# A change to a kernel

A Trainium2 kernel in raw Bass. Each change is traced through the code before it is run; then its result is given, and at the end why.

## The inputs

From the reference program:

~~~python
D_MODEL = 1024
BATCH = 1
SEQ = 256
DEPTH = 1
HEAD_DIM = 64
NSA_HEADS = 8
NSA_KV_GROUPS = 2
NSA_HPG = NSA_HEADS // NSA_KV_GROUPS
NSA_WIDTH = NSA_HEADS * HEAD_DIM
NSA_KV_COLS = NSA_KV_GROUPS * HEAD_DIM
FOX_HEADS = 8
FOX_WIDTH = FOX_HEADS * HEAD_DIM
CMP_BLOCK = 32
CMP_STRIDE = 16
CMP_HIDDEN = 256
SEL_BLOCK = 64
SEL_TOPN = 16
SEL_Q_BLOCK = 32
WINDOW = 512
Q_BLOCK = 128
N_EXPERTS = 32
TOP_K = 4
D_FF = D_MODEL
SWIGLU_LIMIT = 7.0
SWIGLU_ALPHA = 1.702
RMS_EPS = 1e-6
NEG_INF = -1e30
FORCED_SCORE = 1e9
S1 = NSA_WIDTH
S2 = S1 + 6 * NSA_KV_COLS
S3 = S2 + 3 * NSA_HEADS
S4 = S3 + 3 * FOX_WIDTH
S5 = S4 + FOX_HEADS
D_IN = S5 + 2 * D_MODEL
kernel_name = 'hybrid_nsa_fox_moe_block'
~~~

The reference program's inputs, by name, type and shape:

~~~text
x: float32 [1, 256, 1024]
g_attn: float32 [1, 1024]
w_in: float32 [1, 1024, 4896]
qn_nsa: float32 [1, 64]
kn_cmp: float32 [1, 64]
kn_sel: float32 [1, 64]
kn_win: float32 [1, 64]
pos_cmp_k: float32 [1, 32, 64]
w_ck1: float32 [1, 2048, 256]
b_ck1: float32 [1, 256]
w_ck2: float32 [1, 256, 64]
b_ck2: float32 [1, 64]
pos_cmp_v: float32 [1, 32, 64]
w_cv1: float32 [1, 2048, 256]
b_cv1: float32 [1, 256]
w_cv2: float32 [1, 256, 64]
b_cv2: float32 [1, 64]
b_nsa_gate: float32 [1, 24]
qn_fox: float32 [1, 64]
kn_fox: float32 [1, 64]
b_forget: float32 [1, 8]
w_up_nsa: float32 [1, 512, 1024]
w_up_fox: float32 [1, 512, 1024]
b_merge: float32 [1, 2048]
w_out: float32 [1, 1024, 1024]
g_mlp: float32 [1, 1024]
w_router: float32 [1, 1024, 32]
b_router: float32 [1, 32]
w_e_gate: float32 [1, 32, 1024, 1024]
b_e_gate: float32 [1, 32, 1024]
w_e_up: float32 [1, 32, 1024, 1024]
b_e_up: float32 [1, 32, 1024]
w_e_down: float32 [1, 32, 1024, 1024]
b_e_down: float32 [1, 32, 1024]
~~~

## The kernel

This version passes the check below. Parts that the changes do not touch are left out, as marked.

~~~python
from contextlib import ExitStack
import concourse.bass as bass
from concourse import mybir
ALU = mybir.AluOpType
ACT = mybir.ActivationFunctionType
F32 = mybir.dt.float32
F32R = mybir.dt.float32r
I32 = mybir.dt.int32
AX = mybir.AxisListType
P = 128
T = 256
NT = T // P
D = 1024
KD = D // P
DH = 64
DE = DH + 1
HN = 8
G = 2
HF = 8
NC = 16
CMP_BLOCK, CMP_STRIDE = 32, 16
E = 32
C = 64
ROUNDS = T // C
# ... lines 25 to 30 left out
EX_ORDER = (7, 3, 6, 4, 5, 0, 1, 2)
EX_SLOTS = len(EX_ORDER)
IN_HEADS = EX_SLOTS
STEPS = 4
# ... lines 35 to 41 left out
def build(nc, a, out):
    with ExitStack() as ctx:
        def sb(name, shape, dt=F32):
            return ctx.enter_context(nc.sbuf_tensor(name, shape, dt))
        def sem(name):
            return ctx.enter_context(nc.semaphore(name))
        banks = [ctx.enter_context(nc.psum_tensor(f"bank{i}", [P, 512], F32)) for i in range(4)]
        bank45 = ctx.enter_context(nc.psum_tensor("bank45", [P, 2, 512], F32))
        bank67 = ctx.enter_context(nc.psum_tensor("bank67", [P, 2, 512], F32))
        PJ = [banks[0], banks[1]]
# ... lines 52 to 59 stand in the diff
        LAST_TURN = [TB[0], banks[2]]
        with ExitStack() as parts:
            w_hi, w_lo = (parts.enter_context(nc.sbuf_tensor(n, [P, KD, 512], F32R)) for n in ("w_hi", "w_lo"))
            hT_hi, hT_lo = (parts.enter_context(nc.sbuf_tensor(n, [P, KD, T], F32R)) for n in ("hT_hi", "hT_lo"))
        ring = sb("ring", [P, EX_SLOTS, 4096])
# ... lines 65 to 69 left out
        rows = ring[:, 7, :]
        with ExitStack() as parts:
            oT_lo = parts.enter_context(nc.sbuf_tensor("oT_lo", [P, 4, 2, T], F32R))
        with ExitStack() as parts:
            parts.enter_context(nc.sbuf_tensor("expert_rows", [P, 1536], F32))
# ... lines 75 to 79 left out
        late = ring[:, 6, :]
        work = sb("work", [P, 2304])
        vrow = rows[0:R_ALL, 3712:3712 + P]
# ... lines 83 to 89 left out
        before = upto
# ... lines 91 to 94 left out
        slot_no = sb("slot_no", [P, C])
        t_pos = sb("t_pos", [P, NT])
        small = sb("small", [P, 760])
        route = heads[:, 5632:5632 + (ROUNDS * E + 2 * STEPS) * 4]
        in_tile = sb("in_tile", [P, NT * E])
        round_off = sb("round_off", [P, ROUNDS])
        total_i = sb("total_i", [1, 3], I32)
        e_sel = sb("e_sel", [P, 2, 2 * C], F32R)
# ... lines 103 to 105 left out
        def tok(off, n):
            return rows[:, off:off + NT * n * DE].rearrange("p (t h d) -> p t h d", t=NT, h=n)
        o = 0
        q_tok = rows[:, o:o + NT * HN * DH].rearrange("p (t i u d) -> p t i u d", t=NT, u=G, d=DH); o += NT * HN * DH
        ks_tok, kw_tok = (rows[:, o + NT * G * DH * i:o + NT * G * DH * (i + 1)].rearrange("p (t g d) -> p t g d", t=NT, g=G)
# ... lines 111 to 128 left out
        def hb(off, n=512):
            return heads[:, off:off + n]
        hflat_x = heads[:, 0:2048]
# ... lines 132 to 137 stand in the diff
        sq = [work[:, 512 * i:512 * i + 512] for i in range(2)]
        blk = [work[:, 1024 + 512 * i:1536 + 512 * i].rearrange("p (m g i) -> p m g i", m=16, g=G) for i in range(2)]
        sm = [work[:, 384 * i:384 * i + 384] for i in range(2)]
# ... lines 141 to 151 left out
        gate = sm_(48, "p (t n) -> p t n", t=NT)
# ... lines 153 to 184 left out
        x_in = [sem(f"x_in{t}") for t in range(NT)]
        vec_in, small_in, ebias_in, bdown_in, out_sent = map(sem, (
            "vec_in", "small_in", "ebias_in", "bdown_in", "out_sent"))
        gain_rows_in, kv_lead_in, w_c2_in, w_r_in = map(sem, ("gain_rows_in", "kv_lead_in", "w_c2_in", "w_r_in"))
        gain_turned, gain_kept = sem("gain_turned"), sem("gain_kept")
        ring_in = [sem(f"ring_in{i}") for i in range(EX_SLOTS)] + [sem("in_heads")]
        spare_in = [sem(f"spare_in{i}") for i in range(2)]
        vrow_set, pool_step, consts_made = map(sem, ("vrow_set", "pool_step", "consts_made"))
        mean_made, inv_made = sem("mean_made"), sem("inv_made")
        order_made = sem("order_made")
        v_step, a_step, v_loop_step = sem("vector_step"), sem("scalar_step"), sem("vector_loop_step")
        vec_turned, vec_kept = sem("vec_turned"), sem("vec_kept")
        xn_made, xn_turned, hT_made = sem("xn_made"), sem("xn_turned"), sem("hT_made")
        hT_hi_made, hT_lo_made = sem("hT_hi_made"), sem("hT_lo_made")
        hi_made, chunk_used = sem("hi_made"), sem("chunk_used")
        lo_made, lo_made_v = sem("low_made_by_gpsimd"), sem("low_made_by_vector")
        proj_done, proj_read_a, proj_read_v = sem("proj_done"), sem("proj_read_a"), sem("proj_read_v")
        gates_kept, gates_tanh, f_abs, f_exp, f_ln, f_neg = map(sem, (
            "gates_kept", "gates_tanh", "f_abs", "f_exp", "f_ln", "f_neg"))
        f_summed, f_placed = sem("f_summed"), sem("f_placed")
        kv_turned, blk_made, hid_done, hid_in, hid_tanh, hid_made, hid_rows, hid_turned = map(sem, (
            "kv_turned", "blk_made", "hid_done", "hid_in", "hid_tanh", "hid_made", "hid_rows", "hid_turned"))
        ck_done, ck_kept, ck_turned, ck_ready = map(sem, ("ck_done", "ck_kept", "ck_turned", "ck_ready"))
        turned, kept_a, kept_v = sem("turned"), sem("kept_a"), sem("kept_v")
        cs_done, cs_max, cs_exp, cp_made, cp_turned, cpT_made = map(sem, (
            "cs_done", "cs_max", "cs_exp", "cp_made", "cp_turned", "cpT_made"))
        s_done, s_max, p_made, p_scaled, p_turned, pT_made, o_done = map(sem, (
            "s_done", "s_max", "p_made", "p_scaled", "p_turned", "pT_made", "o_done"))
        merge_done, merge_made = sem("merge_done"), sem("merge_made")
        oT_hi_made, oT_lo_made, up_done, y_made, yT_hi_made, yT_lo_made, out_used, out_done = map(sem, (
            "oT_hi_made", "oT_lo_made", "up_done", "y_made", "yT_hi_made", "yT_lo_made", "out_used",
            "out_done"))
        squared, xn_ready, summed, lg_moved, lg_exp, comb_made = map(sem, ("squared", "xn_ready", "summed", "lg_moved", "lg_exp", "comb_made"))
        lg_done, sel_made, pos_done, route_made, comb_turned, combT_made = map(sem, (
            "lg_done", "sel_made", "pos_done", "route_made", "comb_turned", "combT_made"))
        hot_made, gathered, ex_made = sem("hot_made"), sem("gathered"), sem("ex_made")
        bias_hi_made, bias_made, sel_ready, gain_in = map(sem, ("bias_hi_made", "bias_made", "sel_ready", "gain_in"))
        last_half, load_counted = sem("last_out_half"), sem("load_counted")
        hotw_made, hotw_turned, hotT_made = sem("hotw_made"), sem("hotw_turned"), sem("hotT_made")
        half_done = {m: sem(f"expert_{m}_half_done") for m in ("gate", "up", "down")}
        mat_done = {m: sem(f"expert_{m}_done") for m in ("gate", "up", "down")}
        g_made, sig_made, up_read, eh_made, eh_turned, ehT_made = map(sem, (
# ... lines 227 to 233 stand in the diff
        WIDE = [([q_tok[:, t, i] for t in range(NT)], qT[:, i, :], scaled[:, 16 + i:17 + i]) for i in range(4)] \
            + [([k[:, t] for t in range(NT)], kT, gain_of(row)) for k, kT, row in ((ks_tok, ksT, R_KS), (kw_tok, kwT, R_KW))]
# ... lines 236 to 265 left out
        slot_of = {name: RING[i % len(RING)] for i, name in enumerate(in_ring)}
        slot_of["cv1"] = IN_HEADS
        view, arrives, n_in = {}, {}, [0] * (EX_SLOTS + 1)
        for name, pieces, k, n in BLOCKS:
            s = slot_of[name]
            place = heads if s == IN_HEADS else ring[:, s, :]
            view[name] = place[:, 0:k * n].rearrange("p (k n) -> p k n", k=k)
# ... lines 273 to 276 left out
        MERGE, UP, OUT, N_PIECES = N_SPLIT, N_SPLIT + 16, N_SPLIT + 16 + KD, N_SPLIT + 16 + 2 * KD
# ... lines 278 to 288 left out
        freed = {name: block_low_done(b) for b, name in enumerate(SPLIT)}
# ... lines 290 to 297 left out
        def split_piece(j):
# ... lines 299 to 306 left out
            if j < OUT:
                c = j - UP
                return [(view[name][:, :, P * c:P * c + P], (slice(4 * m, 4 * m + 4), q))
                        for m, name in enumerate(("up_nsa", "up_fox"))], ["up_nsa", "up_fox"]
            kk = j - OUT
            name = f"out{kk // 4}"
            return [(view[name][:, kk % 4, :].rearrange("p (a b) -> p a b", b=P), (slice(0, KD), q))], [name]
# ... lines 314 to 317 left out
            last.then_inc(made, 1)
        def wait_block(eng, name):
# ... lines 320 to 325 stand in the diff
                return HEAD.index((m, h))
            i = [(bm, bh) for bm, bh, _ in BODY].index((m, h))
            return len(BODY) * (u + BODY[i][2]) - 2 + i
        LEFT_OUT = [ex_place("gate", h, 0) for h in range(2)]
        def left_out(place):
            return sum(place > left and (place - left) % EX_SLOTS == 0 for left in LEFT_OUT)
        fills = len(BODY) * STEPS // EX_SLOTS
        ex_src = {"gate": "w_e_gate", "up": "w_e_up", "down": "w_e_down"}
# ... lines 334 to 336 left out
        def _(sp):
            for t in range(NT):
                sp.dma_start(x[:, t, :], a["x"][0, P * t:P * t + P, :]).then_inc(x_in[t], 16)
            def load(name, pieces):
                for u, (src, c0, w) in enumerate(pieces):
                    part = slice(DH * u, DH * u + DH) if name == "up_nsa" else slice(0, P)
                    sp.dma_start(view[name][part, :, c0:c0 + w], src).then_inc(ring_in[slot_of[name]], 16)
# ... lines 344 to 346 left out
            sp.dma_start(view["kv"][:, 4:8, :], w_in[:, 4:8, C_KV:C_KV + 512]).then_inc(ring_in[slot_of["kv"]], 16)
# ... lines 348 to 367 left out
            def source(m, h, e):
                src = a[ex_src[m]][0, bass.ds(e, 1)] if not isinstance(e, int) else a[ex_src[m]][0, e:e + 1]
                return src.rearrange("o (h p k) n -> h p (o k n)", h=2, p=P)[h]
# ... lines 371 to 381 stand in the diff
            def expert_head(first, end):
                for m, h in HEAD[first:end]:
                    sp.wait_ge(vrow_set, 1)
# ... lines 385 to 391 stand in the diff
                else:
                    e = sp.snap(sp.to_reg(it & (E - 1)), min_val=0, max_val=E - 1)
                    e_before = sp.snap(sp.to_reg((it - 1) & (E - 1)), min_val=0, max_val=E - 1)
# ... lines 395 to 404 stand in the diff
                            sp.wait_ge(*user)
                    elif first and (m, h) == ("up", 0):
# ... lines 407 to 416 stand in the diff
                    expert_head(0, 1)
                if name == "cv1":
                    sp.wait_ge(squared, NT)
                elif in_ring.index(name) >= len(RING):
# ... lines 421 to 426 left out
                if name == "fv":
                    for q in range(4):
                        for m, bias in enumerate(("b_e_gate", "b_e_up")):
# ... lines 430 to 432 left out
            for u in range(1, STEPS):
                expert_body(0, u)
            with sp.Fori(STEPS, E - STEPS, STEPS) as base:
                for u in range(STEPS):
                    expert_body(base, u)
            sp.wait_ge(route_made, 1)
            total = sp.value_load(total_i[0:1, 0:1], min_val=E, max_val=ROUNDS * E)
            last_step = sp.value_load(total_i[0:1, 1:2], min_val=E - 1, max_val=ROUNDS * E - 1)
            more = sp.value_load(total_i[0:1, 2:3], min_val=0, max_val=ROUNDS * E - E)
            last_base = sp.snap(sp.to_reg(more + (E - STEPS)), min_val=E - STEPS, max_val=ROUNDS * E - STEPS)
            with sp.If(total > E):
                with sp.Fori(E - STEPS, last_base, STEPS) as base:
# ... lines 445 to 455 stand in the diff
                    sp.wait_ge(last_added, 2 * NT * c + 2 * t + 2)
                    dst = out[0, P * t:P * t + P, :].rearrange("p (h c n) -> p h c n", h=2, c=2)
# ... lines 458 to 460 left out
        def _(pool):
# ... lines 462 to 469 left out
            nc.gpsimd.affine_select(out=ident[:, :], in_=ident[:, :], compare_op=ALU.not_equal, fill=1.0,
                                    base=0, pattern=[[-1, P]], channel_multiplier=1).then_inc(consts_made, 1)
            step(nc.gpsimd.memset(ones[:, :], 1.0))
            nc.gpsimd.affine_select(out=upto[:, :], in_=ones[:, :], compare_op=ALU.is_ge, fill=0.0,
                                    base=0, pattern=[[1, P]], channel_multiplier=-1)
            step(nc.gpsimd.iota(causal[:, :], pattern=[[1, T]], base=0, channel_multiplier=0,
                                allow_small_or_imprecise_dtypes=True))
            nc.gpsimd.affine_select(out=causal[:, :], in_=causal[:, :], compare_op=ALU.is_ge, fill=NEG,
                                    base=P, pattern=[[-1, T]], channel_multiplier=1)
            nc.gpsimd.iota(t_pos[:, :], pattern=[[P, NT]], base=0, channel_multiplier=1,
                           allow_small_or_imprecise_dtypes=True)
            nc.gpsimd.iota(slot_no[:, :], pattern=[[1, C]], base=0, channel_multiplier=0,
                           allow_small_or_imprecise_dtypes=True)
            nc.gpsimd.iota(round_off[:, :], pattern=[[-C, ROUNDS]], base=-1, channel_multiplier=0,
# ... lines 484 to 487 left out
            step(nc.gpsimd.affine_select(out=cmask[:, :, :], in_=cmask[:, :, :], compare_op=ALU.is_ge, fill=0.0,
                                         base=1 - CMP_BLOCK, pattern=[[P, NT], [-CMP_STRIDE, NC]], channel_multiplier=1))
            step(nc.gpsimd.iota(cneg[:, :, :], pattern=[[0, NT], [CMP_STRIDE, NC]], base=CMP_BLOCK - 1, channel_multiplier=0,
                                allow_small_or_imprecise_dtypes=True))
            nc.gpsimd.affine_select(out=cneg[:, :, :], in_=cneg[:, :, :], compare_op=ALU.is_ge, fill=NEG,
                                    base=1 - CMP_BLOCK, pattern=[[P, NT], [-CMP_STRIDE, NC]], channel_multiplier=1)
# ... lines 494 to 502 left out
            nc.gpsimd.affine_select(out=spread[:, :].rearrange("p (h c) -> p h c", h=HN),
                                    in_=spread[:, :].rearrange("p (h c) -> p h c", h=HN),
                                    compare_op=ALU.not_equal, fill=1.0, base=0,
                                    pattern=[[0, HN], [-1, NC]], channel_multiplier=1)
            step(nc.gpsimd.memset(own_head[:, :], 1.0))
            step(nc.gpsimd.affine_select(out=own_head[:, :], in_=own_head[:, :], compare_op=ALU.is_ge, fill=0.0,
                                         base=0, pattern=[[-NC, HN]], channel_multiplier=1))
            nc.gpsimd.affine_select(out=own_head[:, :], in_=own_head[:, :], compare_op=ALU.is_ge, fill=0.0,
                                    base=NC - 1, pattern=[[NC, HN]], channel_multiplier=-1)
# ... lines 512 to 529 left out
        def _(act):
# ... lines 531 to 585 left out
            for i in range(12):
# ... lines 587 to 607 left out
                elif b == 1:
# ... lines 609 to 611 left out
                    if t == 1:
                        act.wait_ge(gates_kept, 2)
                        nc.scalar.activation(gate[:, :, :], gates[:, :, 0:24], ACT.Tanh, scale=0.5).then_inc(gates_tanh, 1)
# ... lines 615 to 619 left out
                elif b == 5:
# ... lines 621 to 642 left out
            def keep_high_o(mix):
                act.wait_ge(o_done, mix + 1)
                for j in range(2):
                    nc.scalar.activation(oT_hi[:, OT_PLACE[2 * mix + j]], OB[j].rearrange("p (k t) -> p k t", k=2),
# ... lines 647 to 667 left out
            for kk in range(4, KD):
                act.wait_ge(out_used, kk - 3)
                keep_high(OUT + kk)
                if kk == 5:
# ... lines 672 to 685 left out
                act.wait_ge(hotw_turned, done)
                nc.scalar.activation(hotT, bank45[:, 1, 0:T].rearrange("p (t q) -> p t q", t=NT), ACT.Copy).then_inc(hotT_made, 1)
# ... lines 688 to 707 stand in the diff
                nc.scalar.activation(e_y[:, 256 * c:256 * c + 256], LAST_DOWN[c][:, 256 * c:256 * c + 256], ACT.Copy).then_inc(y_kept, 1)
        @block.vector
        def _(dve):
# ... lines 711 to 723 left out
            def keep_hT_tile(gain_col, bank_list, base, t, js=(0, 1)):
                for j in js:
                    dve.wait_ge(xn_turned, base + 2 * t + j + 1)
# ... lines 727 to 733 left out
            nc.vector.tensor_copy(vcol[:, R_GA:R_GA + KD], TB[0][:, 0:KD]).then_inc(gain_kept, 1)
# ... lines 735 to 754 left out
            step(nc.vector.tensor_copy(vcol[:, KD:R_ALL], TB[0][:, KD:R_ALL]))
# ... lines 756 to 777 left out
            def make_blocks(v):
                dve.wait_ge(kv_turned, v + 1)
                tb = TB[v].rearrange("p (g t) -> p g t", g=G)
                for par in range(2):
                    lo = 64 * par
                    for half in range(2):
                        s0 = CMP_STRIDE * half
                        tv = tb[lo:lo + 64, :, s0:s0 + 240].rearrange("p g (i m u) -> p g i m u", m=8, u=2)[:, :, :, :, par]
                        pcol = vcol[lo:lo + 64, (R_PK, R_PV)[v] + 8 * half:(R_PK, R_PV)[v] + 8 * half + 8]
                        pcol = pcol.unsqueeze(1).unsqueeze(1).to_broadcast([64, G, NC - 1, 8])
                        dst = blk[v][lo:lo + 64, 8 * half:8 * half + 8, :, 0:NC - 1].rearrange("p m g i -> p g i m")
# ... lines 789 to 797 left out
            step(nc.vector.tensor_scalar(gate[:, :, :], gate[:, :, :], 1.0, 0.5, ALU.add, ALU.mult))
# ... lines 799 to 854 left out
            nc.vector.tensor_copy(fk_tok[:, :, :, DH], OB[0][:, 0:16].rearrange("p (t h) -> p t h", t=NT)).then_inc(f_placed, 1)
# ... lines 856 to 921 left out
            def keep_pT(m):
                dve.wait_ge(p_turned, m + 1)
                nc.vector.tensor_copy(prT[m % 2], TB[m % 2][:, 0:384]).then_inc(pT_made, 1)
# ... lines 925 to 1001 left out
            out_banks = [PJ[0], PJ[1], OB[0], OB[1]]
# ... lines 1003 to 1037 left out
            step(nc.vector.scalar_tensor_tensor(out=above[:, :, :], in0=TB[1][:, 0:NT * E].rearrange("p (t e) -> p t e", t=NT),
                                                scalar=1.0, in1=chosen, op0=ALU.add, op1=ALU.mult))
            for t in range(NT):
                nc.vector.scalar_tensor_tensor(out=hot[:, t, :, :], in0=slot_no[:, :].unsqueeze(1).to_broadcast([P, 2, C]), scalar=1.0,
                                               in1=above[:, t, 0:2].unsqueeze(2).to_broadcast([P, 2, C]),
                                               op0=ALU.add, op1=ALU.is_equal).then_inc(hot_made, 1)
            steps = ROUNDS * E
            nc.vector.memset(route[:, steps * 4:], 0.0)
            rt = route[:, 0:steps * 4].rearrange("p (r e j) -> p r e j", r=ROUNDS, e=E)
            for t in range(NT):
                last = nc.vector.tensor_tensor(rt[:, :, :, t], above[:, t, :].unsqueeze(1).to_broadcast([P, ROUNDS, E]),
                                               col(round_off[:, :], E), ALU.add)
            for t in range(NT):
                last = nc.vector.tensor_copy(rt[:, :, :, 2 + t], comb[:, t, :].unsqueeze(1).to_broadcast([P, ROUNDS, E]))
# ... lines 1052 to 1054 left out
            step(nc.vector.tensor_scalar(tot[:, 1:2], tot[:, 0:1], float(C), None, ALU.is_gt))
            for r in range(2, ROUNDS):
                step(nc.vector.scalar_tensor_tensor(out=tot[:, 1:2], in0=tot[:, 0:1], scalar=float(C * r), in1=tot[:, 1:2],
# ... lines 1058 to 1061 left out
            nc.vector.tensor_copy(total_i[:, :], tot[0:1, 2:5]).then_inc(route_made, 1)
            def expert(it, u, first, ends=False):
# ... lines 1064 to 1071 left out
                if not first:
                    keep_hT(it)
                if not ends:
# ... lines 1075 to 1081 left out
                if not first:
                    dve.wait_ge(hotw_turned, it)
                for t in range(NT):
                    last = nc.vector.tensor_scalar(hotw[:, t, :, :], slot_no[:, :].unsqueeze(1).to_broadcast([P, 2, C]),
                                                   now[:, t:t + 1], now[:, 2 + t:3 + t], ALU.is_equal, ALU.mult)
                last.then_inc(hotw_made, 1)
                if not first and not ends:
# ... lines 1089 to 1096 stand in the diff
                    for i in range(2):
                        rows_u, rows_g, rows_s, up = (w.rearrange("q (p k) -> q p k", k=4)[:, :, 2 * i:2 * i + 2]
                                                      for w in (e_u, e_g, e_sig, banks[2][:, :]))
                        step(nc.vector.tensor_scalar(rows_u, up, LIMIT, -LIMIT, ALU.min, ALU.max))
# ... lines 1101 to 1104 left out
                nc.vector.tensor_scalar(e_u, banks[2][:, :], LIMIT, -LIMIT, ALU.min, ALU.max).then_inc(up_read, 1)
                dve.wait_ge(up_read, it + 1)
                dve.wait_ge(g_made, it + 1)
# ... lines 1108 to 1112 left out
            def keep_hT(done):
                dve.wait_ge(eh_turned, done)
                nc.vector.tensor_copy(e_hT, bank45[:, 0, :].rearrange("p (k h s) -> p k h s", h=2, s=C)).then_inc(ehT_made, 1)
            def next_sel(it, u):
                e1 = (it + 1) & (E - 1)
                sel = sel_cols[:, :, e1:e1 + 1] if isinstance(e1, int) else sel_cols[:, :, bass.ds(e1, 1)]
                dve.wait_ge(half_done["up"], it)
                nc.vector.tensor_copy(e_sel[:, (u + 1) % 2, :].rearrange("p (h s) -> p h s", h=2),
                                      sel.to_broadcast([P, 2, C])).then_inc(sel_ready, 1)
            def keep_x(i, u):
                if u % 2 == 0:
                    dst, c = ex_tail, 4
                else:
                    dst, c = ex_lead[((u + 1) // 2) % 2], 0
                dve.wait_ge(gathered, i + 2)
# ... lines 1128 to 1135 stand in the diff
                                                  bank67[:, j % 2, :], ALU.add)
                    ins.then_inc(added if t == 0 else rows_added, 1)
            dve.wait_ge(gain_in, 16)
            keep_x(-1, -1)
            dve.wait_ge(comb_turned, 1)
            nc.vector.tensor_copy(combT, OB[1][0:E, 0:T].rearrange("p (t q) -> p t q", t=NT)).then_inc(combT_made, 1)
            expert(0, 0, True)
            dve.wait_ge(route_made, 1)
            total = dve.value_load(total_i[0:1, 0:1], min_val=E, max_val=ROUNDS * E)
            for u in range(1, STEPS):
                expert(u, u, False)
            more = dve.value_load(total_i[0:1, 2:3], min_val=0, max_val=ROUNDS * E - E)
            last_base = dve.snap(dve.to_reg(more + (E - STEPS)), min_val=E - STEPS, max_val=ROUNDS * E - STEPS)
            with dve.Fori(STEPS, last_base, STEPS) as base:
                for u in range(STEPS):
                    expert(base + u, u, False)
            for u in range(STEPS):
# ... lines 1153 to 1161 stand in the diff
                        dve.wait_ge(last_spread, 2 * NT * c + 2 * t + h + 1)
                        o = 512 * h + 256 * c
                        nc.vector.tensor_tensor(x[:, t, o:o + 256], x[:, t, o:o + 256], LAST_BANKS[c][t][h][:, 256 * c:256 * c + 256],
                                                ALU.add).then_inc(last_added, 1)
        @block.tensor
        def _(pe):
# ... lines 1168 to 1175 left out
            for _ in range(10):
                mm(OB[0][:, 0:P], ident[:, :], ident[:, :], start=True, stop=True)
            pe.wait_ge(gain_rows_in, 16)
            nc.tensor.transpose(TB[0][:, 0:KD], vrow[0:KD, :], ident[0:KD, 0:KD]).then_inc(gain_turned, 1)
# ... lines 1180 to 1183 left out
            for _ in range(6):
                mm(TB[1][:, 0:P], ident[:, :], ident[:, :], start=True, stop=True)
            def project(i, name, n, between={}):
# ... lines 1187 to 1192 left out
                if t == 0:
                    for k in range(KD):
                        pe.wait_ge(hi_made, KD * b + k + 1)
                        for h in (hT_hi, hT_lo):
                            mm(ps[:, 0:n], h[:, k, q], w_hi[:, k, 0:n], start=(k == 0 and h is hT_hi), stop=False)
# ... lines 1198 to 1216 left out
            def turn_heads(n):
                if n >= 2:
                    pe.wait_ge((kept_a, kept_v)[n % 2], n // 2)
                if n < N_WIDE:
                    for t, src in enumerate(WIDE[n][0]):
                        last = nc.tensor.transpose(TB[n % 2][:, P * t:P * t + P], src.rearrange("p u d -> p (u d)"), ident[:, :])
                else:
                    src, dst, h0, gain = UNITS[n - N_WIDE]
                    for h in range(2):
                        for t in range(NT):
                            last = nc.tensor.transpose(TB[n % 2][0:DE, 256 * h + P * t:256 * h + P * t + P],
                                                       src[:, t, h0 + h, :], ident[:, :])
                last.then_inc(turned, 1)
            def project_first():
                for t in range(NT):
                    for k in range(KD):
# ... lines 1233 to 1236 left out
                        for h in (hT_hi, hT_lo):
                            mm(PROJ[t][:, :], h[:, k, P * t:P * t + P], w_hi[:, k, :], start=(k == 0 and h is hT_hi), stop=False)
# ... lines 1239 to 1249 left out
            nc.tensor.transpose(TB[0][:, 0:R_ALL], vrow[:, :], ident[0:R_ALL, 0:R_ALL]).then_inc(vec_turned, 1)
# ... lines 1251 to 1253 left out
            for v in range(2):
                for g in range(G):
                    for t in range(NT):
                        last = nc.tensor.transpose(TB[v][:, 256 * g + P * t:256 * g + P * t + P],
# ... lines 1258 to 1282 left out
            mm(OB[0][:, 8:16], upto[:, :], fb[:, 1, :], start=False, stop=True).then_inc(f_summed, 1)
# ... lines 1284 to 1437 left out
            turned_banks = [PJ[0], PJ[1], OB[0], OB[1]]
            def out_piece(kk, t, halves=(0, 1)):
                q, w = slice(P * t, P * t + P), quarter(OUT + kk)
                for h in halves:
                    ps = (S, TB)[t][h][:, :].rearrange("p (a b) -> p a b", b=P)
                    hs = slice(4 * h, 4 * h + 4)
                    mm(ps, yT_hi[:, kk, q], w_hi[:, hs, w], start=(kk == 0), stop=False)
                    mm(ps, yT_lo[:, kk, q], w_hi[:, hs, w], start=False, stop=False)
                    last = mm(ps, yT_hi[:, kk, q], w_lo[:, hs, w], start=False, stop=(kk == KD - 1))
                return last
            for kk in range(4):
                pe.wait_ge(yT_lo_made, kk + 1)
                if kk == 0:
                    pe.wait_ge(yT_lo_made, 4)
                pe.wait_ge(*low_done(OUT + kk + 1))
                out_piece(kk, 0)
                out_piece(kk, 1).then_inc(out_used, 1)
            pe.wait_ge(yT_lo_made, KD)
            for kk in range(4, KD):
                pe.wait_ge(*low_done(OUT + kk + 1))
                last = out_piece(kk, 0)
            last.then_inc(out_done, 1)
            for kk in range(4, KD):
                last = out_piece(kk, 1, (0,))
# ... lines 1462 to 1470 left out
            for kk in range(4, KD):
                last = out_piece(kk, 1, (1,))
# ... lines 1473 to 1487 left out
            def keep_warm(n, bank=S[0]):
                for _ in range(n):
                    mm(bank[:, 0:P], ident[:, :], ones[:, :], start=True, stop=True)
            keep_warm(11)
            pe.wait_ge(sel_made, 1)
            pe.wait_ge(order_made, 1)
            mm(TB[1][:, 0:E], before[:, :], chosen[:, 0, :], start=True, stop=True)
            mm(TB[1][:, E:2 * E], ones[:, :], chosen[:, 0, :], start=True, stop=False)
            mm(TB[1][:, E:2 * E], before[:, :], chosen[:, 1, :], start=False, stop=True).then_inc(pos_done, 1)
            mm(S[1][:, 0:E], ones[:, :], chosen[:, 0, :], start=True, stop=False)
            mm(S[1][:, 0:E], ones[:, :], chosen[:, 1, :], start=False, stop=True).then_inc(load_counted, 1)
            def gather(n, half, newest, bank=banks[0]):
                if newest:
                    pe.wait_ge(hot_made, n)
                for k in range(4):
                    c = P * (4 * half + k)
                    for t in range(NT):
# ... lines 1505 to 1512 stand in the diff
                else:
                    s, nth = EX_ORDER[place % EX_SLOTS], place // EX_SLOTS + 1 - (left_out(place) if in_last else 0)
                    pe.wait_ge(ring_in[s], n_in[s] + 16 * nth + base * (16 * fills // STEPS))
                    w = ring[:, s, :].rearrange("p (k n) -> p k n", k=4)
                if h == 0 and m != "down":
                    pe.wait_ge(sel_ready, it + 1)
# ... lines 1519 to 1526 stand in the diff
                last.then_inc((half_done, mat_done)[h][m], 1)
            def scatter(i, t, biases=False):
                if biases and t == 0:
                    pe.wait_ge(combT_made, 1)
                    pe.wait_ge(bdown_in, 16)
                if t == 0:
                    pe.wait_ge(y_kept, i + 1)
                    pe.wait_ge(hotT_made, i + 1)
                    if not (isinstance(i, int) and i == 0):
                        pe.wait_ge(rows_added, i * 2)
                for h in range(2):
                    if t == 1:
                        pe.wait_ge(added, i * 2 + h + 1)
                    if biases:
                        mm(bank67[:, h, :], combT[:, t, :], b_down[:, 512 * h:512 * h + 512], start=True, stop=False)
                    mm(bank67[:, h, :], hotT[C * h:C * h + C, t, :], e_y[C * h:C * h + C, :], start=not biases, stop=True).then_inc(spread_done, 1)
            def x_of(u):
                c = C * (u % 2)
                return lambda kk: (ex_lead[(u // 2) % 2][:, kk, c:c + C] if kk < 4 else ex_tail[:, kk - 4, c:c + C])
            def h_of(kk):
                return e_hT[:, kk % 4, kk // 4, :]
            def turn_hot(done):
                pe.wait_ge(hotw_made, done)
                for t in range(NT):
                    last = nc.tensor.transpose(bank45[:, 1, P * t:P * t + P], hotw[:, t, :, :].rearrange("p u s -> p (u s)"), ident[:, :])
                last.then_inc(hotw_turned, 1)
            def turn_h(done):
                pe.wait_ge(eh_made, done)
                for k in range(4):
                    last = nc.tensor.transpose(bank45[:, 0, P * k:P * k + P], e_h[:, P * k:P * k + P], ident[:, :])
                last.then_inc(eh_turned, 1)
            def expert(base, u, first=False, in_last=False):
                it = base + u
                if u % 2 == 0:
                    pe.wait_ge(ex_made, it + 1)
                if not first:
                    pe.wait_ge(g_made, it)
                product("gate", 0, banks[1], x_of(u), it, base, u, first, in_last)
                if not first:
# ... lines 1566 to 1572 stand in the diff
                    pe.wait_ge(ehT_made, it)
                    product("down", 0, banks[3], h_of, it - 1, base, u - 1, False, in_last)
                    product("down", 1, banks[3], h_of, it - 1, base, u - 1, False, in_last)
                if u % 2 == 0:
                    pe.wait_ge(ex_made, it + 2)
                product("gate", 1, banks[1], x_of(u), it, base, u, first, in_last)
# ... lines 1579 to 1590 stand in the diff
                last = nc.tensor.transpose(OB[1][0:E, P * t:P * t + P], comb[:, t, :], ident[:, :])
            last.then_inc(comb_turned, 1)
            gather(2, 0, True, FIRST_LEAD)
            gather(None, 1, False)
            pe.wait_ge(bias_made, 2)
            expert(0, 0, True)
            pe.wait_ge(route_made, 1)
            total = pe.value_load(total_i[0:1, 0:1], min_val=E, max_val=ROUNDS * E)
            last_step = pe.value_load(total_i[0:1, 1:2], min_val=E - 1, max_val=ROUNDS * E - 1)
            for u in range(1, STEPS):
                expert(0, u)
            more = pe.value_load(total_i[0:1, 2:3], min_val=0, max_val=ROUNDS * E - E)
            last_base = pe.snap(pe.to_reg(more + (E - STEPS)), min_val=E - STEPS, max_val=ROUNDS * E - STEPS)
# ... lines 1604 to 1620 stand in the diff
                s, nth = EX_ORDER[place % EX_SLOTS], place // EX_SLOTS + 1 - left_out(place)
                w_last.append((s, n_in[s] + 16 * nth + last_base * (16 * fills // STEPS)))
            def last_product(h, k, c):
# ... lines 1624 to 1650 stand in the diff
                           start=True, stop=True).then_inc(last_spread, 1)
_INS = ['x', 'g_attn', 'w_in', 'qn_nsa', 'kn_cmp', 'kn_sel', 'kn_win', 'pos_cmp_k', 'w_ck1', 'b_ck1', 'w_ck2', 'b_ck2',
        'pos_cmp_v', 'w_cv1', 'b_cv1', 'w_cv2', 'b_cv2', 'b_nsa_gate', 'qn_fox', 'kn_fox', 'b_forget', 'w_up_nsa',
# ... lines 1654 to 1670 left out
~~~

## The check

Each version is built for the chip and then run in the instruction-level simulator with its race detector on. The run must end, and the outputs must be finite and agree with the reference within bounds. A version can fail by a data race, a semaphore race, a deadlock, NaN or inf, wrong values, a read of memory that it has not written, or a refusal by the build. The simulator fills memory that was never written with NaN and refuses most reads of bytes that still belong to an earlier tile.

## Change 1, to the kernel above

~~~diff
--- before.py
+++ after.py
@@ -52,8 +52,8 @@
         S = [banks[2], banks[3]]
         TB = [bank45[:, 0, :], bank45[:, 1, :]]
         OB = [bank67[:, 0, :], bank67[:, 1, :]]
-        LAST_BANKS = [[OB, [banks[1], banks[2]]], [TB, [banks[3], banks[0]]]]
-        LAST_DOWN = [banks[3], banks[0]]
+        LAST_BANKS = [[[banks[2], banks[3]], TB], [OB, [banks[0], banks[1]]]]
+        LAST_DOWN = [banks[1], banks[0]]
         PROJ = [bank67[:, 0, :], bank67[:, 1, :], banks[2], banks[3]] + [banks[0], banks[1]] * 4
         LIFT = [banks[0], banks[1], banks[2], banks[3], bank67[:, 0, :], bank67[:, 1, :], banks[0], banks[1]]
         FIRST_LEAD = banks[2]
@@ -132,6 +132,7 @@
         ex_lead = [hflat_x[:, 512 * i:512 * i + 512].rearrange("p (k s) -> p k s", s=2 * C) for i in range(2)]
         ex_tail = hflat_x[:, 1024:1536].rearrange("p (k s) -> p k s", s=2 * C)
         e_g, e_sig, e_u, e_h, e_y = (hb(2560 + 512 * i) for i in range(5))
+        last_hT = hb(0).rearrange("p (k h s) -> p k h s", h=2, s=C)
         e_hT = hb(5120).rearrange("p (k h s) -> p k h s", h=2, s=C)
         b_down = heads[0:E, 6176:7200]
         bias_hi = oT_hi[:, 0:2].rearrange("p a b t -> p (a b t)").rearrange("p (m n) -> p m n", m=2)
@@ -227,7 +228,7 @@
             "g_made", "sig_made", "up_read", "eh_made", "eh_turned", "ehT_made"))
         y_kept, spread_done, added, rows_added = map(sem, (
             "y_kept", "spread_done", "added", "rows_added"))
-        last_in = {m: sem(f"last_quarter_of_{m}_in") for m in ("up", "down")}
+        last_in = [sem(f"last_down_{h}_second_half_in") for h in range(2)]
         last_down, last_spread, last_added = sem("last_down_half"), sem("last_spread"), sem("last_added")
         def gain_of(r):
             return vcol[:, r:r + 1]
@@ -320,6 +321,7 @@
             s, v = arrives[name]
             eng.wait_ge(ring_in[s], v)
         BODY = [("gate", 0, 0), ("down", 0, 1), ("down", 1, 1), ("gate", 1, 0), ("up", 0, 0), ("up", 1, 0)]
+        LAST_BODY = [("gate", 0, 0), ("gate", 1, 0), ("up", 0, 0), ("up", 1, 0), ("down", 0, 1), ("down", 1, 1)]
         HEAD = [("gate", 0), ("gate", 1), ("up", 0), ("up", 1)]
         def ex_place(m, h, u, first=False):
             if first:
@@ -371,11 +373,11 @@
             def load_half(m, h, e, place):
                 s = EX_ORDER[place % EX_SLOTS]
                 sp.dma_start(ring[:, s, :], source(m, h, e)).then_inc(ring_in[s], 16)
-            def load_quarters(m, e, place):
-                s = EX_ORDER[place % EX_SLOTS]
+            def load_quarters(h):
+                s = EX_ORDER[ex_place("down", h, STEPS - 1) % EX_SLOTS]
                 for i in range(2):
                     part = slice(2048 * i, 2048 * i + 2048)
-                    sp.dma_start(ring[:, s, part], source(m, 1, e)[:, part]).then_inc((ring_in[s], last_in[m])[i], 16)
+                    sp.dma_start(ring[:, s, part], source("down", h, E - 1)[:, part]).then_inc((ring_in[s], last_in[h])[i], 16)
             def load_spares():
                 for h in range(2):
                     sp.dma_start(spare[:, h, :], source("gate", h, E - STEPS)).then_inc(spare_in[h], 16)
@@ -385,7 +387,7 @@
                     for user in ex_freed[ex_place(m, h, 0, True)]:
                         sp.wait_ge(*user)
                     load_half(m, h, 0, ex_place(m, h, 0, True))
-            def expert_body(base, u, last=False, ends=False):
+            def expert_body(base, u, last=False, body=BODY):
                 it = base + u
                 if isinstance(it, int):
                     e, e_before, now, prev = it, it - 1, it, it - 1
@@ -395,10 +397,10 @@
                     now, prev = sp.to_reg(it), sp.to_reg(it - 1)
                 freed_by = [(half_done["up"], prev), (mat_done["up"], prev), (half_done["gate"], now),
                             (half_done["down"], prev), (mat_done["down"], prev), (mat_done["gate"], now)]
-                for i, (m, h, back) in enumerate(BODY):
+                for i, (m, h, back) in enumerate(body):
                     if last and m == "gate":
                         continue
-                    place = ex_place(m, h, u - back)
+                    place = len(BODY) * u - 2 + i
                     first = isinstance(it, int) and it == 1
                     if first and place < EX_SLOTS:
                         for user in ex_freed[place]:
@@ -407,10 +409,7 @@
                         sp.wait_ge(half_done["gate"], 1)
                     else:
                         sp.wait_ge(*freed_by[i])
-                    if ends and (m, h) == ("up", 1):
-                        load_quarters(m, E - 1, place)
-                    else:
-                        load_half(m, h, e_before if back else e, place)
+                    load_half(m, h, e_before if back else e, place)
             for i, (name, pieces, k, n) in enumerate(BLOCKS):
                 if name == "up_nsa":
                     load_spares()
@@ -445,11 +444,11 @@
                     for u in range(STEPS):
                         expert_body(base, u)
             for u in range(STEPS):
-                expert_body(last_base, u, u == 0, u == STEPS - 1)
+                expert_body(last_base, u, u == 0, LAST_BODY if u == STEPS - 1 else BODY)
             sp.wait_ge(mat_done["up"], last_step)
-            load_half("down", 0, E - 1, ex_place("down", 0, STEPS - 1))
+            load_quarters(0)
             sp.wait_ge(half_done["gate"], total)
-            load_quarters("down", E - 1, ex_place("down", 1, STEPS - 1))
+            load_quarters(1)
             xo = x[:, :, :].rearrange("p t (h c n) -> p t h c n", h=2, c=2)
             for c in range(2):
                 for t in range(NT):
@@ -688,20 +687,27 @@
             def keep_y(done):
                 act.wait_ge(mat_done["down"], done)
                 nc.scalar.activation(e_y, banks[3][:, :], ACT.Copy).then_inc(y_kept, 1)
-            def expert(it, first):
+            def expert(it, first, ends=False):
                 if not first:
                     keep_hot(it)
-                    keep_y(it)
+                    if not ends:
+                        keep_y(it)
                 act.wait_ge(g_made, it + 1)
                 nc.scalar.activation(e_sig, e_g, ACT.Sigmoid, scale=SWISH).then_inc(sig_made, 1)
+                if ends:
+                    keep_y(it)
             expert(0, True)
             act.wait_ge(route_made, 1)
             total = act.value_load(total_i[0:1, 0:1], min_val=E, max_val=ROUNDS * E)
             for u in range(1, STEPS):
                 expert(u, False)
-            with act.Fori(STEPS, total, STEPS) as base:
+            more = act.value_load(total_i[0:1, 2:3], min_val=0, max_val=ROUNDS * E - E)
+            last_base = act.snap(act.to_reg(more + (E - STEPS)), min_val=E - STEPS, max_val=ROUNDS * E - STEPS)
+            with act.Fori(STEPS, last_base, STEPS) as base:
                 for u in range(STEPS):
                     expert(base + u, False)
+            for u in range(STEPS):
+                expert(last_base + u, False, u == STEPS - 1)
             keep_hot(total)
             for c in range(2):
                 act.wait_ge(last_down, c + 1)
@@ -1089,8 +1095,8 @@
                     next_sel(it, u)
                 dve.wait_ge(mat_done["gate"], it + 1)
                 nc.vector.tensor_scalar(e_g, banks[1][:, :], LIMIT, None, ALU.min).then_inc(g_made, 1)
-                if not first:
-                    add_rows(it - 1, 2 if ends else 4)
+                if not first and not ends:
+                    add_rows(it - 1)
                 dve.wait_ge(mat_done["up"], it + 1)
                 if ends:
                     dve.wait_ge(sig_made, it + 1)
@@ -1128,8 +1134,8 @@
                 bank = FIRST_LEAD if isinstance(i, int) and i < 0 else banks[0]
                 nc.vector.tensor_tensor(dst, bank[:, :].rearrange("p (k s) -> p k s", s=2 * C),
                                         col(gain_m[:, c:c + 4], 2 * C), ALU.mult).then_inc(ex_made, 1)
-            def add_rows(i, end=4, first=0):
-                for j in range(first, end):
+            def add_rows(i):
+                for j in range(4):
                     t, h = j // 2, j % 2
                     dve.wait_ge(spread_done, i * 4 + j + 1)
                     ins = nc.vector.tensor_tensor(x[:, t, 512 * h:512 * h + 512], x[:, t, 512 * h:512 * h + 512],
@@ -1153,9 +1159,10 @@
                 expert(last_base + u, u, False, u == STEPS - 1)
             for i in range(2):
                 dve.wait_ge(eh_turned, total + i)
-                nc.vector.tensor_copy(e_hT[:, 2 * i:2 * i + 2], LAST_TURN[i][:, 256 * i:256 * i + 256].rearrange(
+                nc.vector.tensor_copy(last_hT[:, 2 * i:2 * i + 2], LAST_TURN[i][:, 256 * i:256 * i + 256].rearrange(
                     "p (k h s) -> p k h s", h=2, s=C)).then_inc(ehT_made, 1)
-            add_rows(last_base + (STEPS - 2), 4, 2)
+            add_rows(last_base + (STEPS - 2))
+            dve.wait_ge(rows_added, (last_base + (STEPS - 1)) * 2)
             for c in range(2):
                 for t in range(NT):
                     for h in range(2):
@@ -1505,8 +1512,8 @@
                         last = mm(bank[:, P * k:P * k + P], xn[:, t, c:c + P], hot[:, t, :, :].rearrange("p u s -> p (u s)"),
                                   start=(t == 0), stop=(t == NT - 1))
                 last.then_inc(gathered, 1)
-            def product(m, h, bank, lhs, it, base, u, first=False, in_last=False):
-                place = ex_place(m, h, u, first)
+            def product(m, h, bank, lhs, it, base, u, first=False, in_last=False, place=None):
+                place = ex_place(m, h, u, first) if place is None else place
                 if in_last and place in LEFT_OUT:
                     pe.wait_ge(spare_in[h], 16)
                     w = spare[:, h, :].rearrange("p (k n) -> p k n", k=4)
@@ -1519,8 +1526,6 @@
                     mm(bank[:, :], e_sel[:, u % 2, :], bias_parts[:, (m == "up") * 1, :], start=True, stop=False)
                 for k in range(4):
                     kk = 4 * h + k
-                    if in_last and u == STEPS - 1 and (m, kk) == ("up", 6):
-                        pe.wait_ge(last_in["up"], 16)
                     for half in range(2):
                         last = mm(bank[C * half:C * half + C, :], lhs(kk), w[:, k, 512 * half:512 * half + 512],
                                   start=(kk == 0 and m == "down"), stop=(kk == KD - 1))
@@ -1566,7 +1571,7 @@
                     turn_h(it)
                 if u % 2 == 0 and not first:
                     gather(None, 1, False)
-                elif u % 2 and not (in_last and u == STEPS - 1):
+                elif u % 2:
                     gather(it + 3, 0, True)
                 if not first:
                     turn_hot(it)
@@ -1579,12 +1584,9 @@
                 if not first:
                     scatter(it - 1, 0, isinstance(it, int) and it == 3)
                 product("up", 0, banks[2], x_of(u), it, base, u, first, in_last)
-                ends = in_last and u == STEPS - 1
-                if not first and not ends:
+                if not first:
                     scatter(it - 1, 1, isinstance(it, int) and it == 3)
                 product("up", 1, banks[2], x_of(u), it, base, u, first, in_last)
-                if ends:
-                    scatter(it - 1, 1)
             pe.wait_ge(xn_ready, 1)
             pe.wait_ge(comb_made, 1)
             for t in range(NT):
@@ -1604,17 +1606,28 @@
             with pe.Fori(STEPS, last_base, STEPS) as base:
                 for u in range(STEPS):
                     expert(base, u)
-            for u in range(STEPS):
+            for u in range(STEPS - 1):
                 expert(last_base, u, False, True)
-            pe.wait_ge(g_made, total)
-            keep_warm(2, banks[1])
+            u = STEPS - 1
+            it = last_base + u
+            def last_piece(i):
+                m, h, back = LAST_BODY[i]
+                bank, rows = {"gate": (banks[1], x_of(u)), "up": (banks[2], x_of(u)), "down": (banks[3], h_of)}[m]
+                product(m, h, bank, rows, it - back if back else it, last_base, u - back, False, True, len(BODY) * u - 2 + i)
+            pe.wait_ge(g_made, it)
+            last_piece(0)
+            turn_h(it)
+            turn_hot(it)
+            for i in range(1, 4):
+                last_piece(i)
+            pe.wait_ge(ehT_made, it)
+            last_piece(4)
             for i in range(2):
                 pe.wait_ge(eh_made, total + i)
                 for k in range(2 * i, 2 * i + 2):
                     last = nc.tensor.transpose(LAST_TURN[i][:, P * k:P * k + P], e_h[:, P * k:P * k + P], ident[:, :])
                 last.then_inc(eh_turned, 1)
-                if i == 0:
-                    turn_hot(total)
+            last_piece(5)
             w_last = []
             for h in range(2):
                 place = ex_place("down", h, STEPS - 1)
@@ -1624,27 +1637,32 @@
                 w = ring[:, w_last[h][0], :].rearrange("p (k n) -> p k n", k=4)
                 for half in range(2):
                     o = 512 * half + 256 * c
-                    last = mm(LAST_DOWN[c][C * half:C * half + C, 256 * c:256 * c + 256], h_of(4 * h + k), w[:, k, o:o + 256],
+                    last = mm(LAST_DOWN[c][C * half:C * half + C, 256 * c:256 * c + 256], last_hT[:, k, h, :], w[:, k, o:o + 256],
                               start=(h == 0 and k == 0), stop=(h == 1 and k == 3))
                 return last
-            pe.wait_ge(ring_in[w_last[0][0]], w_last[0][1])
-            for i in range(2):
-                pe.wait_ge(ehT_made, total + i)
+            for h in range(2):
+                pe.wait_ge(ring_in[w_last[h][0]], w_last[h][1])
+                if h == 0:
+                    pe.wait_ge(ehT_made, total + 1)
                 for c in range(2):
-                    for k in range(2 * i, 2 * i + 2):
-                        last_product(0, k, c)
-            pe.wait_ge(ring_in[w_last[1][0]], w_last[1][1])
-            for c in range(2):
-                for k in range(2):
-                    last_product(1, k, c)
-            pe.wait_ge(last_in["down"], 16)
-            for c in range(2):
-                last_product(1, 2, c)
-                last_product(1, 3, c).then_inc(last_down, 1)
+                    last_product(h, 0, c)
+                    last_product(h, 1, c)
+                if h == 1:
+                    scatter(it - 1, 1)
+                    turn_hot(total)
+                pe.wait_ge(last_in[h], 16)
+                for c in range(2):
+                    last_product(h, 2, c)
+                    last = last_product(h, 3, c)
+                    if h == 1:
+                        last.then_inc(last_down, 1)
+                if h == 0:
+                    scatter(it - 1, 0)
             pe.wait_ge(hotT_made, total)
-            pe.wait_ge(rows_added, last_step + last_step)
             for c in range(2):
                 pe.wait_ge(y_kept, total + c)
+                if c == 1:
+                    pe.wait_ge(rows_added, last_step + last_step)
                 for t in range(NT):
                     for h in range(2):
                         mm(LAST_BANKS[c][t][h][:, 256 * c:256 * c + 256], hotT[C * h:C * h + C, t, :], e_y[C * h:C * h + C, 256 * c:256 * c + 256],
~~~

### Trace

1. Hunks in order.
 - LAST_BANKS and LAST_DOWN get new PSUM banks.
 - `last_hT` = heads[0:512].
 - `last_in` becomes a two-item list.
 - LAST_BODY gives a new order for places 16..21. `load_quarters(h)` now covers both last down halves.
 - SP: `expert_body` takes `body`, and place = 6u-2+i.
 - ACT: `ends` moves `keep_y` behind the sigmoid, and the loop is peeled by `last_base`.
 - DVE: no `add_rows` in `ends`. The last copies go to `last_hT`, then come a full `add_rows` and a self-wait on rows_added.
 - PE: `product` takes `place`. The last expert is written out, the two last scatters fall among the last products, and the rows_added wait moves to c == 1.

2. Ring places. For BODY, 6u-2+i equals `ex_place(m, h, u - back)`. With LAST_BODY at u=3: gate0 16, gate1 17, up0 18, up1 19, down0 20, down1 21. `freed_by[i]` goes by position, so does it still match the old occupants, places 8..13? They are up0(u1), up1(u1), gate0(u2), down0(u1), down1(u1), gate1(u2). The list is half up prev, mat up prev, half gate now, half down prev, mat down prev, mat gate now. It matches item by item, because the old occupants follow BODY.

3. Place 23 (down0 of the last expert) reuses place 15, up1 of u2. The wait `mat_done["up"], last_step` counts total-1 experts, which includes u2. Place 24 reuses place 16, gate0 of u3, under `half_done["gate"], total`. Both hold.

4. Counts. Place 17: left_out = 1 (17-1 = 16), nth = 3-1 = 2. Slot index 1 gets no place 1 in the last group, so 9 and 17 are fills 1 and 2. Places 18, 19, 20 and 21 have nth 3. Places 23 and 24 have nth 3 and 4. Each slot gets one 16 per place on ring_in. For 23 and 24 that 16 comes from columns 0:2048 (k 0,1), and `last_in[h]` covers k 2,3. PE waits for each before the matching k. No second load shares a `last_in` semaphore.

5. SP against PE for deadlock. SP's waits before place 21 concern only u1 and u2 work, the last being mat gate `now` = it. Its next wait is mat up = it, also in u2. Only then does it need last_piece(0), whose weights (16) came first. No cycle.

6. PE, last expert, it = total-1. `g_made, it` frees banks[1]. `turn_h(it)` waits for eh_made it, so DVE has read banks[2] before up0 writes it. Does down(it-1) overwrite an unread banks[3]? The scatter in u2 waited for y_kept it-1, so no. `ehT_made, it` precedes last_piece(4), and e_hT is not rewritten afterwards, since the final copies go to `last_hT`.

7. Is `last_hT` over live bytes? It is ex_lead[0]. `x_of(3)` reads ex_lead[(3//2)%2] = ex_lead[1] and ex_tail. ex_lead[0] was read last by u=1, and DVE has since waited for later mat_done["up"] values. The next `keep_x` into ex_lead[0] would be that of u=3, and PE no longer gathers there. The DVE lines holding that call are left out; they are unchanged, and PE's old gather guard had the same condition. Layout: last_hT[:, k, h] equals `h_of(4h+k)`'s indexing, and DVE fills k 0..3 in two copies. PE waits for ehT_made total+1 before any last_product (counts: total-1 from experts, then two).

8. ACT. With `ends`: hotT for it, sigmoid, `keep_y(it)`. The sigmoid needs g_made total, from gate1, which comes before down, so DVE's wait on sig_made can be met. keep_y waits for mat_done down it, from last_piece(5), which follows eh_made total+1. Had keep_y stayed in front of the sigmoid there would be a cycle; the moved line removes it. Fori(STEPS, last_base) plus four peeled steps gives 4..27 and 28..31 for total = 32.

9. Late scatters, i = it-1 = total-2. scatter(i,0) waits for y_kept it, hotT_made it, and rows_added 2i, which u2's DVE add_rows gives. scatter(i,1) waits for added 2i+1 and 2i+2, from DVE `add_rows(last_base+2)`, which waits for spread_done 4i+1 and up. DVE reaches it once the two copies are done, and those need only transposes issued earlier. No cycle.

10. Are e_y or hotT overwritten early? ACT's last e_y writes wait for last_down, which increments after scatter(i,1). hotT's write waits for hotw_turned total, issued after scatter(i,1). The Trainium skill's TensorE page states that MATMULs complete in program order, so those increments cover the scatters.

11. LAST_DOWN. banks[1] c=0: DVE's gate read precedes sig_made, hence eh_made. banks[0] c=1: its last gather was in u2, and its reader was waited for by ex_made it+2 there. Groups for c=0 and c=1 lie in different banks, and the halves lie in different quadrants, so no start clears another group's bits. Between them only OB and TB[1] are written.

12. Final spread c=0. banks[2]: its turned half was read, ehT_made total+1. banks[3]: y_kept it, waited in scatter(i,0). TB[0]: read by the same copies. TB[1]: hotT_made total. ACT meanwhile may read banks[0], which c=0 does not touch. c=1: OB needs add_rows done, `rows_added, last_step + last_step` = 2(total-1), met. banks[0] and banks[1] need y_kept total+1, met. DVE reads banks 2, 3 and TB while PE writes OB, 0 and 1; these are disjoint. PE moves to another bank after each last_spread.

13. x read-after-write on DVE: PE's c=0 spread no longer implies rows_added. The new `dve.wait_ge(rows_added, (last_base+3)*2)` = 2(total-1) closes it for t=1. t=0 is covered by added -> scatter t=1 -> spread_done.

14. Removed waits: `last_in["up"]` goes together with its split load. `g_made, total` guarded the keep_warm writes to banks[1], and step 11 covers that bank. hotw is guarded by hotw_turned it and hotw_made total, as before.

15. Forecast: no fault is found. The riskiest new access is the c=0 spread into banks[2], banks[3] and TB without rows_added; ehT_made total+1, y_kept it and hotT_made total close it, while the DVE self-wait protects x. The remaining risk is in the left-out DVE lines. The version should pass.

Verdict before the run: it passes the check (chance of passing: 87 in 100).

### Result

The version passed the check. It also gave the right result on a Trainium2 chip.

## Why change 1 passed

A near version failed with a data race:

~~~text
RaceCondition: Single-core race (core 0)
READ(x) without proper synchronization with prior op WRITE(x) which is DVE instruction #931, but this READ is only synchronized with DVE instructions through #930.
Prior Instruction I-2746 : DVE TensorTensor wait:S[spread_done]>=R[DVE_tmp_2743] out=[dt.float32@x_set+1024:[[2048, 128], [1, 512]]] in=[dt.float32@x_set+1024:[[2048, 128], [1, 512]], dt.float32@bank67_set:[[1024, 128], [1, 512]]] op=AluOpType.add  update:S[rows_added]++1
[cut]
~~~

From that version to this one:

~~~diff
--- before.py
+++ after.py
@@ -1163,4 +1163,5 @@
                     "p (k h s) -> p k h s", h=2, s=C)).then_inc(ehT_made, 1)
             add_rows(last_base + (STEPS - 2))
+            dve.wait_ge(rows_added, (last_base + (STEPS - 1)) * 2)
             for c in range(2):
                 for t in range(NT):
~~~

The easiest place to break was `x` at the end of the DVE stream. This change moves PE's wait `rows_added, last_step + last_step` behind `if c == 1:`. A c = 0 `last_spread` therefore no longer shows that `add_rows(last_base + (STEPS - 2))` has finished.

The t = 0 adds stay ordered: `added` is awaited by PE's t = 1 scatter, whose `spread_done` DVE awaits. The t = 1 adds increment only `rows_added`. The line `dve.wait_ge(rows_added, (last_base + (STEPS - 1)) * 2)` covers them. There are two increments per expert through total-2, so the target 2(total-1) is exact, and DVE waits on adds it has already issued.

The near version lacks only that line. Its message names a write at `x_set+1024`, 512 wide, updating `rows_added`: with 1024 columns per t, this is t = 1, h = 0. The unsynchronised `READ(x)` is likely the final add's read of that half. "Only through #930" fits the preceding t = 0, h = 1 add, reached through `added`. Before the change, PE's `rows_added` wait preceded both c.

The deciding rule is on the Trainium skill's Vector page: DVE order alone does not make a same-engine read-after-write safe. The message enforces it. The near version on a chip: not run.

The trace in hindsight. Step 13 decided it: it found that the c = 0 spread no longer implies `rows_added`, and separated t = 1 from t = 0 exactly as the message does. Recounted: places 16 to 21, 23 and 24 with their nth values, `ehT_made` total+1, `y_kept` total and total+1, and `rows_added` 2(total-1). Step 7 rested on left-out DVE lines for the `keep_x` call, and step 6 on the left-out line that increments `eh_made`. The pass in the simulator and the right result on the chip bear out both for the tested inputs.

To carry over. When a change moves or narrows a cross-engine wait, list the same-engine read-after-write pairs that it ordered indirectly. Check each pair for a semaphore path of its own, since adds to one tensor may signal different semaphores.
